# A change to a kernel

A Trainium2 kernel in raw Bass. Each change is traced through the code before it is run; then its result is given, and at the end why.

## The inputs

From the reference program:

~~~python
D_MODEL = 2048
BATCH = 1
SEQ = 256
DEPTH = 1
D_MIX = D_MODEL
D_CONV = D_MIX // 2
CONV_HEADS = 16
D_POOL = D_MIX - D_CONV
POOL_WINDOWS = (2, 4, 8, 16)
N_POOL_GROUPS = len(POOL_WINDOWS)
POOL_GROUP_DIM = D_POOL // N_POOL_GROUPS
CONV_WIDTH = 3
D_IN_PROJ = 3 * D_CONV + D_POOL
D_FF = 4 * D_MODEL
EPS = 1e-6
kernel_name = "hybrid_shortconv_pool_sqrelu_trunk"
_drawn_inputs = setup_inputs
def setup_inputs(seed: int = 0) -> dict:
    key = jax.random.key(seed)
    ks = jax.random.split(key, 12)
    f32 = jnp.float32
    x = jax.random.normal(ks[0], (BATCH, SEQ, D_MODEL), f32)
    w_in = jax.random.normal(ks[1], (DEPTH, D_MODEL, D_IN_PROJ), f32) * D_MODEL ** -0.5
    conv_w = jax.random.normal(ks[2], (DEPTH, CONV_WIDTH, D_CONV), f32) * CONV_WIDTH ** -0.5
    pool_w = jax.random.normal(ks[3], (DEPTH, N_POOL_GROUPS, POOL_GROUP_DIM, POOL_GROUP_DIM), f32) * POOL_GROUP_DIM ** -0.5
    pool_scale = 1.0 + 0.1 * jax.random.normal(ks[4], (DEPTH, D_POOL), f32)
    w_out = jax.random.normal(ks[5], (DEPTH, D_MIX, D_MODEL), f32) * D_MIX ** -0.5
    norm_mix = 1.0 + 0.05 * jax.random.normal(ks[6], (DEPTH, D_MODEL), f32)
    norm_mlp = 1.0 + 0.05 * jax.random.normal(ks[7], (DEPTH, D_MODEL), f32)
    w_up = jax.random.normal(ks[8], (DEPTH, D_MODEL, D_FF), f32) * D_MODEL ** -0.5
    w_down = jax.random.normal(ks[9], (DEPTH, D_FF, D_MODEL), f32) * D_FF ** -0.5
    norm_final = 1.0 + 0.05 * jax.random.normal(ks[10], (D_MODEL,), f32)
    return {"x": x, "w_in": w_in, "conv_w": conv_w, "pool_w": pool_w, "pool_scale": pool_scale,
            "w_out": w_out, "norm_mix": norm_mix, "norm_mlp": norm_mlp, "w_up": w_up,
            "w_down": w_down, "norm_final": norm_final}
def setup_inputs(seed=0):
    import zlib
    import numpy as np
    out = dict(_drawn_inputs(seed))
    spreads = {}
    factors = {}
    for name, (base, spread) in spreads.items():
        noise = np.random.default_rng([zlib.crc32(name.encode()), seed]).standard_normal(out[name].shape)
        drawn = base * np.exp(spread * noise) if base else spread * noise
        out[name] = __import__('jax').numpy.asarray(drawn.astype(out[name].dtype))
    for name, factor in factors.items():
        out[name] = (out[name] * factor).astype(out[name].dtype)
    return out
~~~

## The kernel

This version passes the check below. Parts that the changes do not touch are left out, as marked.

~~~python
import concourse.bass as bass
from concourse import mybir
from contextlib import ExitStack
import numpy as np
D = 2048
S = 256
P = 128
D_CONV = D_POOL = D // 2
WINDOWS = (2, 4, 8, 16)
GROUP = D_POOL // len(WINDOWS)
D_FF = 4 * D
EPS = 1e-6
KT = D // P
NT = 4
BLOCK_COLS = NT * P
CHUNKS = 4
CK = KT // CHUNKS
CHUNK_W = CK * BLOCK_COLS
IN_BLOCKS = (3 * D_CONV + D_POOL) // BLOCK_COLS
OUT_BLOCKS = D // BLOCK_COLS
FIRST_OUT = IN_BLOCKS
W_UP = FIRST_OUT + OUT_BLOCKS
UPS = D_FF // BLOCK_COLS
LEAD = 2
SEVENS = UPS - 1
SLICES = UPS // 2
OUT_UNITS = 2
OUT_ITEMS = 22
FIRST_UP = FIRST_OUT + 6
SKIPPED = CHUNKS * FIRST_UP - CHUNKS * FIRST_OUT - OUT_ITEMS
FIRST_ITEM = CHUNKS * FIRST_UP
PLAINS = 4
PLAIN_OF = ((0, 0), (1, 0), (0, 1), (1, 1))
PLAIN_RAW = (0, 1, 0, 0)
PLAIN_BANK = (0, 2)
# ... lines 36 to 44 left out
            order.append(("s7_t3", d + 1))
        order += [("s5_t1", d), ("up", t, 3), ("a22_t4", d), ("n3_b22", d)]
    d = SEVENS - 1
    return order + [("plain", 0), ("a11_b11", d), ("plain", 1), ("n6_t2", d), ("plain", 2),
                    ("s5_t1", d), ("a12_b21", d), ("n3_b22", d), ("plain", 3), ("a22_t4", d)]
ITEM = {name: FIRST_ITEM + i for i, name in enumerate(item_order())}
def out_order():
    return [(name, o) for o in range(OUT_UNITS)
            for name in ("s7_t3", "a11_b11", "a_n0", "n6_t2", "a12_b21", "a_n1", "s5_t1", "a22_t4",
                         "b_n0", "n3_b22", "b_n1")]
OUT = {name: CHUNKS * FIRST_OUT + i for i, name in enumerate(out_order())}
S7, A11, N6, S5, A12, N3, A22, A21 = range(8)
QUADS = 7
POOL_JOBS = 2
HALVES = S // P
IN_CROSSES = IN_BLOCKS + POOL_JOBS
POOL_AFTER = 6
PAD = max(WINDOWS) // 2
EDGE = max(WINDOWS)
G_MIX, G_MLP = 0, KT
GAINS = 2 * KT
CONV_W = 2 * KT
POOL_SCALE = CONV_W + 3 * (KT // 2)
EDGE_INV = POOL_SCALE + KT // 2
IDENT = EDGE_INV + len(WINDOWS) * EDGE
PARAMS = IDENT + P
X_GROUPS = ((1, 2), (2, 4), (4, 8), (8, 12), (12, KT))
WARM_UP = 10
def turn(n):
    return n if isinstance(n, int) and n < POOL_AFTER else n + POOL_JOBS
def build(nc, x_t, x_rows, w_stream, w_quads, pool_w, params, g_final, out):
    F32, F32R = mybir.dt.float32, mybir.dt.float32r
    ALU, ACT = mybir.AluOpType, mybir.ActivationFunctionType
    ctx = ExitStack()
    with ctx:
        def sb(name, shape, dt=F32):
            return ctx.enter_context(nc.sbuf_tensor(name, shape, dt))
        def sem(name):
            return ctx.enter_context(nc.semaphore(name))
        w_raw = sb("w_raw", [P, CHUNKS, CHUNK_W])
        w_hi = sb("w_hi", [P, CHUNKS, CHUNK_W], F32R)
        w_lo = sb("w_lo", [P, CHUNKS, CHUNK_W], F32R)
        x = sb("x", [P, HALVES, D])
        act_a = sb("act_a", [P, KT, 2 * S], F32R)
        act_b = sb("act_b", [P, KT, 2 * S], F32R)
        mix_mem = sb("mix_mem", [P, (KT // 2) * (PAD + S) + (KT // 2) * (2 + S)])
        win = sb("win", [P, 2, 2, PAD + S])
        cross = sb("cross", [P, NT, S])
        val = sb("val", [P, NT, S])
        first = sb("first", [P, S + PARAMS])
        inv_rms, prm = first[:, 0:S], first[:, S:S + PARAMS]
        ones = sb("ones", [P, P])
        tok = sb("tok", [P, 5, HALVES])
        r_tok = sb("r_tok", [P, HALVES])
        ssq = sb("ssq", [P, HALVES, OUT_BLOCKS])
        ps = ctx.enter_context(nc.psum_tensor("ps", [P, 2 * NT, 2 * S], F32))
# ... lines 101 to 115 left out
        def junk(t):
            return cross[:, 2 * t:2 * t + 2, :]
        def junk_wide(t):
            return act_b[:, 4 * t:4 * t + 4, :]
# ... lines 120 to 128 left out
        raw_loaded = [sem(f"raw_loaded{c}") for c in range(CHUNKS)]
# ... lines 130 to 132 left out
        lo_ready = sem("lo_ready")
# ... lines 134 to 188 left out
        consts_set = sem("consts_set")
# ... lines 190 to 194 left out
        def bank_halves(parity, half):
            return ps[:, NT * parity:NT * parity + NT, half * S:(half + 1) * S]
        def turned_tile(j, i):
            at = S * (i % 2)
            return ps[:, row_bank(j) + i // 2, at:at + S]
        def row_bank(j):
            return NT + 2 * (j % 2)
        def quad_hi_of(g):
            return quads[:, g, :, 0:P]
        def quad_lo_of(g):
            return quads[:, g, :, P:2 * P]
        def quad_count(s, g):
            if s == SLICES - 1:
                return QUADS * s + {S7: 1, A11: 2, A21: 3, A12: 4, A22: 5, N6: 6, S5: 7, N3: 8}[g]
            return QUADS * s + g + 1
        def fold_count(d, term):
            if term == "s7_t3":
                return 1 if d == 0 else fold_count(d - 1, "a12_b21") + 1
            if d + 1 < SEVENS:
                nth = {"a11_b11": 1, "n6_t2": 2, "a12_b21": 3, "s5_t1": 5, "n3_b22": 6, "a22_t4": 7}
            else:
                nth = {"a11_b11": 1, "n6_t2": 2, "s5_t1": 3, "a12_b21": 4, "n3_b22": 5, "a22_t4": 6}
            return 1 + 7 * d + nth[term]
        def up_values(t):
            return val if t % 2 else held
        def x_quad(d, t, n):
            at = BLOCK_COLS * (2 * (d % 2) + n)
            return x[:, t, at:at + BLOCK_COLS]
        def out_folds(o, term):
            return 7 * o + ("s7_t3", "a11_b11", "n6_t2", "a12_b21", "s5_t1", "a22_t4",
                            "n3_b22").index(term) + 1
        def x_done(j):
            return out_folds(j // 2, "n3_b22" if j % 2 else "a22_t4")
        def out_raws(slot, o, nth):
            if slot == 2:
                return FIRST_OUT + o + 1
            return FIRST_OUT + 2 * o + nth + 1
        def lead_raws(t, c):
            return W_UP + t + 1 - (2 if c == 2 else 0)
        def bank_b(d):
            return NT + 1 + d % 2
        def plain_raw(f):
            slot = PLAIN_RAW[f]
            return slot, W_UP + LEAD + 2 * (UPS - LEAD) + PLAIN_RAW[:f].count(slot)
        def x_cols(j):
            return x[:, :, BLOCK_COLS * j:BLOCK_COLS * (j + 1)]
        def hi(a, k0, k1):
            return a[:, k0:k1, 0:S]
        def lo(a, k0, k1):
            return a[:, k0:k1, S:2 * S]
        def col(c):
            return prm[:, c:c + 1]
        def x_tile(k):
            return x_feat[:, k, :] if k else first[:, 0:S]
        def x_group(k):
            return [i for i, (k0, _) in enumerate(X_GROUPS) if k0 == k]
        def piece(k):
            return slice(BLOCK_COLS * (k % CK), BLOCK_COLS * (k % CK + 1))
        def is_last(k):
            return k % CK == CK - 1
        block = ctx.enter_context(nc.Block())
        @block.sync
        def _(sp):
            def load_x(i):
                k0, k1 = X_GROUPS[i]
                sp.dma_start(x_feat[:, k0:k1, :], x_t[:, k0:k1, :]).then_inc(x_loaded[i], 16)
            def load_chunk(n, c):
                sp.wait_ge(lo_ready, 4 * n + (c - 3))
                sp.dma_start(w_raw[:, c, :], w_stream[bass.ds(4 * n + c, 1), :, :]
                             .rearrange("a p w -> (a p) w")).then_inc(raw_loaded[c], 16)
            for k in range(KT):
                for i in x_group(k):
                    load_x(i)
                sp.dma_start(w_raw[:, k // CK, piece(k)], w_stream[k // CK, :, piece(k)])\
                  .then_inc(raw_loaded[k // CK] if is_last(k) else piece_loaded[k], 16)
                if k == 7:
                    sp.dma_start(first[:, S + GAINS:S + PARAMS], params[:, S + GAINS:S + PARAMS])\
                      .then_inc(consts_loaded, 16)
            load_chunk(1, 0)
            load_chunk(1, 1)
            for t in range(HALVES):
                sp.dma_start(x[:, t, :], x_rows[:, t, :]).then_inc(x_rows_loaded[t], 16)
            load_chunk(1, 2)
            load_chunk(1, 3)
            with sp.Fori(2, FIRST_OUT) as n:
                for c in range(CHUNKS):
                    load_chunk(n, c)
            def load_out(to, o, n, c, loaded):
                sp.dma_start(to, w_stream[CHUNKS * (FIRST_OUT + 2 * o + n) + c, :, :]).then_inc(loaded, 16)
            def load_out_raw(slot, o, n, c, before):
                sp.wait_ge(lo_ready, before + 1)
                load_out(w_raw[:, slot, :], o, n, c, raw_loaded[slot])
            last_in = CHUNKS * (FIRST_OUT - 1)
            sp.wait_ge(taps, 6)
            load_out(sums_out[0], 0, 1, 0, out_base_loaded[0])
            load_out_raw(0, 0, 0, 2, last_in)
            load_out_raw(1, 0, 1, 2, last_in + 1)
            load_out_raw(2, 0, 0, 0, last_in + 2)
            load_out_raw(3, 0, 0, 1, last_in + 3)
            load_out_raw(0, 0, 0, 3, OUT["a_n0", 0])
            sp.wait_ge(value_ready, 2)
            load_out(sums_out[1], 1, 1, 0, out_base_loaded[1])
            load_out_raw(3, 0, 1, 1, OUT["a12_b21", 0])
            load_out_raw(1, 0, 1, 3, OUT["a_n1", 0])
            load_out_raw(2, 1, 0, 0, OUT["s5_t1", 0])
            load_out_raw(0, 1, 0, 2, OUT["b_n0", 0])
            load_out_raw(3, 1, 0, 1, OUT["n3_b22", 0])
            load_out_raw(1, 1, 1, 2, OUT["b_n1", 0])
            load_out_raw(0, 1, 0, 3, OUT["a_n0", 1])
            load_out_raw(3, 1, 1, 1, OUT["a12_b21", 1])
            load_out_raw(1, 1, 1, 3, OUT["a_n1", 1])
            def load_lead(t, c, before):
                sp.wait_ge(lo_ready, before + 1)
                sp.dma_start(w_raw[:, c, :], w_stream[CHUNKS * (W_UP + t) + c, :, :])\
                  .then_inc(raw_loaded[c], 16)
            load_lead(0, 2, OUT["s5_t1", 1])
            load_lead(0, 0, OUT["b_n0", 1])
# ... lines 312 to 315 left out
            def load_up(t, c, before):
                sp.wait_ge(lo_ready, before + 1)
                sp.dma_start(w_raw[:, c % 2, :], w_stream[CHUNKS * (W_UP + t) + c, :, :])\
                  .then_inc(raw_loaded[c % 2], 16)
            def load_quad(to, d, n, before, loaded):
                sp.wait_ge(lo_ready, before + 1)
                sp.dma_start(to, w_quads[4 * d + n, :, :]).then_inc(loaded, 16)
            def load_sum_base(d):
                before = ITEM["up", 1, 0] if d < 2 else ITEM["a22_t4", d - 2]
                load_quad(sums[d % 2], d, 1, before, sum_base_loaded[d % 2])
            sp.wait_ge(value_ready, 2)
            load_sum_base(0)
            for t in range(LEAD, UPS):
# ... lines 329 to 331 left out
                load_quad(w_raw[:, 2, :], d, 0, ITEM["up", 1, 2] if lead else ITEM["s5_t1", d - 1],
                          raw_loaded[2])
                load_up(t, 1, ITEM["up", t - 1, 1 if lead else 3])
                if d + 1 < SEVENS:
# ... lines 336 to 341 left out
            def load_plain(f, before):
                slot, _ = plain_raw(f)
                k, n = PLAIN_OF[f]
                load_quad(w_raw[:, slot, :], SEVENS, 2 * k + n, before, raw_loaded[slot])
# ... lines 346 to 349 left out
            load_quad(w_raw[:, 3, :], d, 2, ITEM["n3_b22", d - 1], raw_loaded[3])
            sp.wait_ge(lo_ready, ITEM["a22_t4", SEVENS - 2] + 1)
            sp.dma_start(g_row, g_final[0:1, :].to_broadcast([P, D])).then_inc(g_loaded, 16)
            load_plain(2, ITEM["plain", 0])
            load_quad(w_raw[:, 1, :], d, 3, ITEM["plain", 1], raw_loaded[1])
            load_plain(3, ITEM["plain", 2])
            def store(t, j):
                cols = slice(BLOCK_COLS * j, BLOCK_COLS * (j + 1))
                sp.dma_start(out[:, t, cols], x[:, t, cols]).then_inc(out_stored, 16)
            for t in range(HALVES):
                sp.wait_ge(out_by_dve, 2 * t + 1)
                store(t, 3)
                sp.wait_ge(out_by_act, 2 * t + 1)
                store(t, 2)
                sp.wait_ge(out_by_dve, 2 * t + 2)
                store(t, 1)
                if t == 0:
                    sp.wait_ge(out_by_act, 2)
                    store(0, 0)
            sp.wait_ge(out_stored, 16 * HALVES * OUT_BLOCKS)
        @block.gpsimd
        def _(pool):
            pool.memset(ones[:, :], 1.0).then_inc(consts_set, 1)
            pool.memset(win[:, :, :, 0:PAD], 0.0).then_inc(consts_set, 1)
            pool.wait_ge(x_lo_ready, KT)
            pool.memset(v[:, :, 0:PAD], 0.0).then_inc(v_pads_zero, 1)
            pool.wait_ge(pool_w_ready, 1)
            pool.memset(u[:, :, 0:2], 0.0).then_inc(u_pads_zero, 1)
            def add_out(to, o, n, c, added):
                pool.dma_start(to, w_stream[CHUNKS * (FIRST_OUT + 2 * o + n) + c, :, :],
                               accum_op=ALU.add).then_inc(added, 16)
            def make_out_t3(o):
                pool.wait_ge(out_base_loaded[o], 16)
                add_out(sums_out[o], o, 1, 1, out_t3_added[o])
            def add_later_sums(o):
                pool.wait_ge(lo_ready, OUT["s7_t3", o] + 1)
                add_out(sums_out[o], o, 0, 0, out_t2_added[o])
                pool.wait_ge(lo_ready, OUT["a11_b11", o] + 1)
                add_out(w_raw[:, 2, :], o, 1, 0, out_t1_added[o])
                pool.wait_ge(lo_ready, OUT["n6_t2", o] + 1)
                add_out(sums_out[o], o, 0, 1, out_t4_added[o])
            make_out_t3(0)
# ... lines 392 to 394 left out
            def add_quad(to, d, n, added):
                pool.dma_start(to, w_quads[4 * d + n, :, :], accum_op=ALU.add).then_inc(added, 16)
            def make_t3(d):
                pool.wait_ge(sum_base_loaded[d % 2], 16 * (d // 2 + 1))
                add_quad(sums[d % 2], d, 3, t3_added[d % 2])
            make_t3(0)
            for d in range(SEVENS):
                pool.wait_ge(lo_ready, ITEM["s7_t3", d] + 1)
                add_quad(sums[d % 2], d, 0, t2_added)
                if d + 1 < SEVENS:
                    make_t3(d + 1)
                pool.wait_ge(lo_ready, ITEM["a11_b11", d] + 1)
                add_quad(w_raw[:, 2, :], d, 1, t1_added)
                pool.wait_ge(lo_ready, ITEM["n6_t2", d] + 1)
                add_quad(sums[d % 2], d, 2, t4_added)
        @block.tensor
        def _(pe):
            def by_hi(bank, weights_hi, act, first):
                return pe.matmul(ps[:, bank, :], weights_hi, act, start=first, stop=False)
            def by_lo(bank, weights_lo, act, last):
                return pe.matmul(ps[:, bank, 0:S], weights_lo, act[:, 0:S], start=False, stop=last)
            def hi_of_chunk(src, c, t):
                for k in range(CK):
                    for nt in range(NT):
                        at = BLOCK_COLS * k + P * nt
                        by_hi(NT * (t % 2) + nt, w_hi[:, c, at:at + P], src[:, CK * c + k, :],
                              c == 0 and k == 0)
            def lo_of_chunk(src, c, t):
                for k in range(CK):
                    for nt in range(NT):
                        at = BLOCK_COLS * k + P * nt
                        mm = by_lo(NT * (t % 2) + nt, w_lo[:, c, at:at + P], src[:, CK * c + k, :],
                                   c == CHUNKS - 1 and k == CK - 1)
                return mm
            def pair(bank, weights_hi, weights_lo, act, first, last):
                if last:
                    pe.matmul(ps[:, bank, 0:S], weights_lo, act[:, 0:S], start=False, stop=False)
                mm = pe.matmul(ps[:, bank, :], weights_hi, act, start=first, stop=last)
                if not last:
                    mm = pe.matmul(ps[:, bank, 0:S], weights_lo, act[:, 0:S], start=False, stop=False)
                return mm
            def gemm_block(n, src, half, acts_before=None, norm=None, norm_after=0,
# ... lines 437 to 439 left out
                for c in range(CHUNKS):
# ... lines 441 to 444 left out
                    if norm is not None and c == norm_after // CK:
                        pe.wait_ge(summed, turn(n))
                        spread_norm(norm)
                    pe.wait_ge(lo_ready, 4 * n + (c + 1))
                    lo_of_chunk(src, c, half).then_inc(chunk_used, 1)
                    if turn_after is not None and c == 0:
                        turn_x(turn_after)
            def spread_norm(r):
                pe.wait_ge(diag_ready, HALVES * (r + 1))
                for t in range(HALVES):
                    mm = pe.matmul(ps[:, 0, P * t:P * (t + 1)], ones[:, :], diag[:, t, :],
                                   start=True, stop=True)
                mm.then_inc(spread, 1)
            def turn_x(j):
                pe.wait_ge(summed, turn(FIRST_OUT + j) + 1)
                pe.wait_ge(folded_out, x_done(j))
                pe.wait_ge(consts_loaded, 16)
                if j >= 2:
                    pe.wait_ge(act_ready, 4 + (j - 1))
                for i in range(NT):
                    for t in range(HALVES):
                        at = BLOCK_COLS * j + P * i
                        mm = pe.transpose(turned_tile(j, i)[:, P * t:P * (t + 1)],
                                          x[:, t, at:at + P], prm[:, IDENT:IDENT + P])
                mm.then_inc(turned, 1)
            def pool_job(j):
                pe.wait_ge(diff_act, 2 * j + 2)
                pe.wait_ge(summed, POOL_AFTER + j - 1)
                for g in (2 * j, 2 * j + 1):
                    for dt in range(2):
                        bank = NT * (j % 2) + 2 * (g % 2) + dt
                        for kc in range(2):
                            at = S * kc + P * dt
                            mm = pair(bank, pool_hi[:, g, at:at + P], pool_lo[:, g, at:at + P],
                                      act_b[:, 2 * g + kc, :], kc == 0, kc == 1)
                mm.then_inc(pool_done, 1)
            pe.wait_ge(consts_set, 1)
            for _ in range(WARM_UP):
                pe.matmul(ps[:, 2 * NT - 1, 0:P], ones[:, :], ones[:, :], start=True, stop=True)
            for k in range(KT):
                c = k // CK
                pe.wait_ge(x_lo_ready, k + 1)
                if is_last(k):
                    pe.wait_ge(hi_ready, c + 1)
                else:
                    pe.wait_ge(piece_hi, k - c + 1)
                for nt in range(NT):
                    at = BLOCK_COLS * (k % CK) + P * nt
                    by_hi(nt, w_hi[:, c, at:at + P], act_a[:, k, :], k == 0)
                if is_last(k):
                    pe.wait_ge(lo_ready, c + 1)
                else:
                    pe.wait_ge(piece_lo, k - c + 1)
                for nt in range(NT):
                    at = BLOCK_COLS * (k % CK) + P * nt
                    mm = by_lo(nt, w_lo[:, c, at:at + P], act_a[:, k, :], k == KT - 1)
                if is_last(k):
                    mm.then_inc(chunk_used, 1)
            pe.wait_ge(consts_set, 2)
            gemm_block(1, act_a, 1, norm=0, norm_after=11)
            pe.wait_ge(inv_rms_ready, 1)
            with pe.Fori(1, POOL_AFTER // 2) as i:
                gemm_block(2 * i, act_a, 0, before_pool=True)
                gemm_block(2 * i + 1, act_a, 1, before_pool=True)
            pe.wait_ge(pool_w_ready, 1)
            for j in range(POOL_JOBS):
# ... lines 511 to 513 left out
            def weights_of(of, g, k):
                return of[:, g % 4, BLOCK_COLS * k:BLOCK_COLS * (k + 1)]
            def out_term(which, o, bank, first):
                g = OUT[which, o]
                to = ps[:, bank, :]
                if which in ("a11_b11", "a12_b21", "a22_t4"):
                    tile, t = {"a11_b11": (0, 0), "a12_b21": (CK, 0), "a22_t4": (CK, 1)}[which]
# ... lines 521 to 529 left out
                for k in range(CK):
                    pe.matmul(to, of_hi[k], weights_of(w_hi, g, k),
                              start=first and k == 0, stop=False, skip_group_check=not first)
                    pe.matmul(to, of_lo[k], weights_of(w_hi, g, k),
                              start=False, stop=False, skip_group_check=not first)
                pe.wait_ge(lo_ready, g + 1)
                for k in range(CK):
                    mm = pe.matmul(to, of_hi[k], weights_of(w_lo, g, k),
                                   start=False, stop=k == CK - 1, skip_group_check=not first)
                mm.then_inc(chunk_used, 1)
            def out_plain(which, o):
# ... lines 541 to 546 left out
                for k in range(CK):
                    for at in (0, S):
                        for t in range(HALVES):
                            pe.matmul(ps[:, bank + t, :], act_a[:, tile + k, at + P * t:at + P * (t + 1)],
                                      weights_of(w_hi, g, k), start=not second and k == 0 and at == 0,
                                      stop=False)
                pe.wait_ge(lo_ready, g + 1)
                for k in range(CK):
                    for t in range(HALVES):
# ... lines 556 to 590 left out
            def lead_block(t):
                for c in range(CHUNKS):
# ... lines 593 to 597 left out
                    if t == 1 and c == 1:
                        pe.wait_ge(summed, turn(W_UP) + 1)
                        spread_norm(1)
                    pe.wait_ge(lo_ready, g + 1)
                    lo_of_chunk(act_a, c, t).then_inc(chunk_used, 1)
                    if t == 0 and c < 2:
# ... lines 604 to 608 left out
            def up_chunk(t, c):
# ... lines 610 to 613 left out
                for k in range(CK):
                    for nt in range(NT):
                        at = BLOCK_COLS * k + P * nt
                        by_hi(nt, w_hi[:, g % 4, at:at + P], act_a[:, CK * c + k, :],
                              c == 0 and k == 0)
                pe.wait_ge(lo_ready, g + 1)
                for k in range(CK):
                    for nt in range(NT):
# ... lines 622 to 625 left out
            def term(which, d, quad, bank, first):
# ... lines 627 to 630 left out
                for k in range(CK):
                    pe.matmul(to, quads[:, quad, k, 0:P], weights_of(w_hi, g, k),
                              start=first and k == 0, stop=False, skip_group_check=not first)
                    pe.matmul(to, quads[:, quad, k, P:2 * P], weights_of(w_hi, g, k),
                              start=False, stop=False, skip_group_check=not first)
                pe.wait_ge(lo_ready, g + 1)
                for k in range(CK):
                    mm = pe.matmul(to, quads[:, quad, k, 0:P], weights_of(w_lo, g, k),
# ... lines 639 to 662 left out
            def plain(f, halves, done):
# ... lines 664 to 668 left out
                for k in range(CK):
                    for at in (0, P):
                        for t in halves:
                            pe.matmul(ps[:, bank + t, :], quads[:, of_half[t], k, at:at + P],
                                      weights_of(w_hi, g, k), start=k2 == 0 and k == 0 and at == 0,
                                      stop=False)
                pe.wait_ge(lo_ready, g + 1)
                for k in range(CK):
                    for t in halves:
# ... lines 678 to 703 left out
        def _(act):
            act.dma_start(first[:, 0:S + GAINS], params[:, 0:S + GAINS]).then_inc(params_loaded, 16)
            def split(n, c):
                act.wait_ge(raw_loaded[c], 16 * n + 16)
                if not (isinstance(n, int) and n == 0):
                    act.wait_ge(chunk_used, 4 * n + (c - 3))
                act.activation(w_hi[:, c, :], w_raw[:, c, :], ACT.Copy).then_inc(hi_ready, 1)
            def take_cross(t, parity):
                if not (isinstance(t, int) and t == 0):
                    act.wait_ge(summed, t)
                act.activation(cross[:, :, :], bank_halves(parity, 1), ACT.Copy).then_inc(cross_ready, 1)
            def take_block(n, parity):
                act.wait_ge(chunk_used, 4 * n + 4)
                take_cross(turn(n), parity)
            def section(n, parity):
                for c in range(CHUNKS - 1):
                    split(n, c)
                take_block(n - 1, parity)
                split(n, CHUNKS - 1)
            def square_half(t, j, count):
                act.wait_ge(ssq_ready, count - HALVES)
                act.activation(junk(count % 2), x[:, t, BLOCK_COLS * j:BLOCK_COLS * (j + 1)],
                               ACT.Square, accum_out=ssq[:, t, j:j + 1]).then_inc(ssq_ready, 1)
            def square_rows(j, before):
                for t in range(HALVES):
                    square_half(t, j, before + t + 1)
            def root(r, t0, t1):
                act.wait_ge(mean_ready, r + 1)
                act.activation(tok_root[:, t0:t1], tok_mean[:, t0:t1], ACT.Sqrt)\
                   .then_inc(root_ready, 1)
            def take_spread(r):
                act.wait_ge(spread, r + 1)
                act.activation(inv_rms[:, :], ps[:, 0, 0:S], ACT.Copy).then_inc(inv_rms_ready, 1)
            act.wait_ge(consts_set, 1)
            act.activation(tok_root[:, 0:1], ones[:, 0:1], ACT.Sqrt)
            act.wait_ge(params_loaded, 16)
            for k in range(KT):
                for i in x_group(k):
                    act.wait_ge(x_loaded[i], 16)
                act.activation(act_a[:, k, 0:S], x_tile(k), ACT.Copy, scale=col(G_MIX + k))\
                   .then_inc(x_hi_ready, 1)
                act.wait_ge(raw_loaded[k // CK] if is_last(k) else piece_loaded[k], 16)
                act.activation(w_hi[:, k // CK, piece(k)], w_raw[:, k // CK, piece(k)], ACT.Copy)\
                   .then_inc(hi_ready if is_last(k) else piece_hi, 1)
# ... lines 748 to 759 left out
            def diff(g):
                act.wait_ge(diff_ready, g + 1)
                act.activation(hi(act_b, 2 * g, 2 * g + 2), win[:, g % 2, :, PAD:PAD + S], ACT.Copy)\
                   .then_inc(diff_hi, 1)
# ... lines 764 to 801 left out
            def hi_of(g, raw, inc=1):
                act.wait_ge(chunk_used, g - 3)
                act.activation(w_hi[:, g % 4, :], raw, ACT.Copy).then_inc(hi_ready, inc)
            def combo_split(nth, src):
                act.wait_ge(combo_ready, nth + 1)
                act.activation(quad_hi_of(combos[nth]), src, ACT.Copy).then_inc(combo_hi, 1)
            def conv_hi(j):
                act.wait_ge(value_ready, j + 1)
                act.wait_ge(chunk_used, CHUNKS * (FIRST_OUT - 1) + 3 + j)
                act.activation(hi(act_a, 2 * CK + CK * j, 3 * CK + CK * j), val[:, :, :], ACT.Copy)\
                   .then_inc(act_hi_ready, 1)
            def out_hi(which, o):
                g = OUT[which, o]
                slot, nth = {"a_n0": (0, 0), "b_n0": (0, 1), "a_n1": (1, 0), "b_n1": (1, 1),
                             "a11_b11": (2, 0), "a12_b21": (3, 0), "n3_b22": (3, 1)}[which]
                act.wait_ge(raw_loaded[slot], 16 * out_raws(slot, o, nth))
                last = which == "b_n1" and o == OUT_UNITS - 1
                hi_of(g, w_raw[:, slot, :], 1 + (SKIPPED if last else 0))
            def square_turned(j):
                act.wait_ge(summed, turn(FIRST_OUT + j) + 1)
                act.wait_ge(folded_out, x_done(j))
                square_rows(j, HALVES * (1 + j))
            def turned_hi(j):
                act.wait_ge(turned, j + 1)
                for i in range(NT):
                    a = act.activation(act_a[:, NT * j + i, 0:S], turned_tile(j, i), ACT.Copy,
                                       scale=col(G_MLP + NT * j + i))
                a.then_inc(act_hi_ready, 1)
            def lead_hi(t, c):
                act.wait_ge(raw_loaded[c], 16 * lead_raws(t, c))
                hi_of(ITEM["up", t, c], w_raw[:, c, :])
            combo_split(0, combo_a)
            split(7, 0)
            combo_split(1, combo_b)
            combo_split(2, combo_a)
            combo_split(3, combo_b)
            split(7, 1)
            split(7, 2)
            take_block(6, 0)
            split(7, 3)
            act.wait_ge(out_t3_added[0], 16)
            hi_of(OUT["s7_t3", 0], sums_out[0])
            out_hi("a11_b11", 0)
            conv_hi(0)
            out_hi("a_n0", 0)
            take_block(7, 1)
            act.wait_ge(out_t2_added[0], 16)
            hi_of(OUT["n6_t2", 0], sums_out[0])
            out_hi("a12_b21", 0)
            out_hi("a_n1", 0)
            conv_hi(1)
            act.wait_ge(out_t1_added[0], 16)
            hi_of(OUT["s5_t1", 0], w_raw[:, 2, :])
            act.wait_ge(out_t4_added[0], 16)
            hi_of(OUT["a22_t4", 0], sums_out[0])
            out_hi("b_n0", 0)
            out_hi("n3_b22", 0)
            out_hi("b_n1", 0)
            act.wait_ge(out_t3_added[1], 16)
            hi_of(OUT["s7_t3", 1], sums_out[1])
            square_turned(0)
            out_hi("a11_b11", 1)
            out_hi("a_n0", 1)
            turned_hi(0)
# ... lines 866 to 887 left out
            def up_hi(t, c):
                loads = W_UP + LEAD + 2 * (t - LEAD) + c // 2 + 1
                act.wait_ge(raw_loaded[c % 2], 16 * loads)
                hi_of(ITEM["up", t, c], w_raw[:, c % 2, :])
            def take_up(t):
                act.wait_ge(chunk_used, ITEM["up", t, CHUNKS - 1] + 1)
                if t >= 3:
                    act.wait_ge(quad_ready, quad_count((t - 3) // 2, N3))
                act.wait_ge(summed, turn(W_UP) + t)
                banks = bank_halves(1 if t == 1 else 0, 1)
                act.activation(cross[:, :, :], banks, ACT.Copy).then_inc(cross_ready, 1)
            def square_up(t):
                act.wait_ge(value_ready, 2 + t + 1)
                to = up_values(t)
                act.activation(to[:, :, :], to[:, :, :], ACT.Square).then_inc(squared, 1)
            def quad_hi(s, g, src, used_by=None):
                if s and used_by:
                    act.wait_ge(chunk_used, ITEM[used_by, 2 * s - 1] + 1)
                act.activation(quad_hi_of(g), src, ACT.Copy).then_inc(quad_hi_ready, 1)
# ... lines 907 to 916 left out
            for t in range(LEAD, UPS):
# ... lines 918 to 923 left out
                take_up(t - 1)
                act.wait_ge(raw_loaded[2], 16 * (W_UP - 2 + LEAD + d + 1))
                hi_of(ITEM["a11_b11", d], w_raw[:, 2, :])
                square_up(t - 1)
# ... lines 928 to 937 left out
                if folding:
                    act.wait_ge(squared, t)
                    quad_hi(s, A12, val[:, :, 0:P], "a12_b21")
                act.wait_ge(raw_loaded[3], 16 * (W_UP + LEAD + 2 * d + 1))
                hi_of(ITEM["a12_b21", d], w_raw[:, 3, :])
                if folding:
# ... lines 944 to 958 left out
                hi_of(ITEM["a22_t4", d], sums[d % 2])
                act.wait_ge(raw_loaded[3], 16 * (W_UP + LEAD + 2 * d + 2))
                hi_of(ITEM["n3_b22", d], w_raw[:, 3, :])
            def plain_hi(f):
                slot, loads = plain_raw(f)
                act.wait_ge(raw_loaded[slot], 16 * (loads + 1))
                hi_of(ITEM["plain", f], w_raw[:, slot, :])
            d, last_slice = SEVENS - 1, SLICES - 1
            quad_hi(last_slice, A21, held[:, :, P:S])
            plain_hi(0)
            take_up(UPS - 1)
            act.wait_ge(raw_loaded[2], 16 * (W_UP - 2 + LEAD + d + 1))
            hi_of(ITEM["a11_b11", d], w_raw[:, 2, :])
            square_up(UPS - 1)
# ... lines 973 to 985 left out
            hi_of(ITEM["s5_t1", d], w_raw[:, 2, :])
            act.wait_ge(raw_loaded[3], 16 * (W_UP + LEAD + 2 * d + 1))
            hi_of(ITEM["a12_b21", d], w_raw[:, 3, :])
            before = HALVES * (1 + OUT_BLOCKS)
            act.wait_ge(rows_added, 1)
            square_half(0, 2, before + 1)
            square_half(1, 2, before + 2)
            act.wait_ge(raw_loaded[1], 16 * (W_UP + LEAD + 2 * (UPS - LEAD) + 2))
            hi_of(ITEM["n3_b22", d], w_raw[:, 1, :])
            plain_hi(3)
# ... lines 996 to 1006 left out
            def scale_rows(t):
                act.wait_ge(r_ready, 2 + t + 1)
                act.wait_ge(x_times_g, 2 + t)
                for j in (2, 0):
                    xj = x[:, t, BLOCK_COLS * j:BLOCK_COLS * (j + 1)]
                    act.activation(xj, xj, ACT.Copy, scale=r_tok[:, t:t + 1]).then_inc(out_by_act, 1)
# ... lines 1013 to 1023 left out
        def _(dve):
            def split(n, c):
                dve.wait_ge(hi_ready, 4 * n + (c + 1))
                dve.tensor_tensor(out=w_lo[:, c, :], in0=w_raw[:, c, :],
                                  in1=w_hi[:, c, :].bitcast(F32), op=ALU.subtract)\
                   .then_inc(lo_ready, 1)
            def add_halves(t, parity, crosses):
                dve.wait_ge(cross_ready, crosses)
                dve.tensor_tensor(out=val[:, :, :], in0=bank_halves(parity, 0),
                                  in1=cross[:, :, :], op=ALU.add).then_inc(summed, 1)
                dve.wait_ge(summed, t + 1)
            def section(n, before_last, parity, crosses):
                for c in range(CHUNKS - 1):
                    split(n, c)
                add_halves(turn(n - 1), parity, crosses)
                before_last()
                split(n, CHUNKS - 1)
            def by_token():
                return inv_rms[:, None, :].to_broadcast([P, NT, S])
            def times_inv_rms(count, to):
                dve.tensor_tensor(out=to, in0=val[:, :, :], in1=by_token(), op=ALU.mult)\
                   .then_inc(normed, 1)
                dve.wait_ge(normed, count)
            def conv_lo(j):
                k0 = 2 * CK + CK * j
                dve.wait_ge(value_ready, j + 1)
                dve.wait_ge(act_hi_ready, 3 + j)
                dve.tensor_tensor(out=lo(act_a, k0, k0 + NT), in0=val[:, :, :],
                                  in1=hi(act_a, k0, k0 + NT).bitcast(F32), op=ALU.subtract)\
                   .then_inc(act_ready, 1)
                dve.wait_ge(act_ready, 3 + j)
            def lo_of_scaled(to, src, c):
                return dve.scalar_tensor_tensor(out=to[:, S:2 * S], in0=src, scalar=col(c),
                                                in1=to[:, 0:S].bitcast(F32),
                                                op0=ALU.mult, op1=ALU.subtract)
            def sum_squares(r, t0, t1, first, count):
                dve.wait_ge(ssq_ready, count)
                dve.tensor_reduce(out=tok_sum[:, t0:t1], in_=ssq[:, t0:t1, 0:OUT_BLOCKS],
                                  axis=mybir.AxisListType.X, op=ALU.add).then_inc(ssq_summed, 1)
                dve.wait_ge(ssq_summed, first)
            def token_mean(t0, t1, sums):
                dve.tensor_scalar(tok_mean[:, t0:t1], sums, 1.0 / D, EPS, op0=ALU.mult, op1=ALU.add)\
                   .then_inc(mean_ready, 1)
            def token_rms(r, t0, t1):
                mean, inv, tmp = tok_mean[:, t0:t1], tok_inv[:, t0:t1], tok_tmp[:, t0:t1]
                def step(i, op):
                    op.then_inc(newton, 1)
                    dve.wait_ge(newton, 4 * r + i + 1)
# ... lines 1072 to 1079 left out
            def spread_rms(r):
                token_mean(0, HALVES, ssq[:, :, 0] if r == 0 else tok_sum)
                token_rms(r, 0, HALVES)
                for t in range(HALVES):
                    dve.tensor_scalar(diag[:, t, :], prm[:, IDENT:IDENT + P], r_tok[:, t:t + 1], None,
                                      op0=ALU.mult).then_inc(diag_ready, 1)
            for k in range(KT):
# ... lines 1087 to 1092 left out
                dve.tensor_tensor(out=w_lo[:, k // CK, piece(k)], in0=w_raw[:, k // CK, piece(k)],
                                  in1=w_hi[:, k // CK, piece(k)].bitcast(F32), op=ALU.subtract)\
                   .then_inc(lo_ready if is_last(k) else piece_lo, 1)
            split(1, 0)
            split(1, 1)
# ... lines 1098 to 1104 left out
            def window(op):
                op.then_inc(window_step, 1)
                steps[0] += 1
                dve.wait_ge(window_step, steps[0])
# ... lines 1109 to 1130 left out
            def diff_lo(g):
                d = win[:, g % 2, :, :]
                dve.wait_ge(diff_hi, g + 1)
                dve.tensor_tensor(out=lo(act_b, 2 * g, 2 * g + 2), in0=d[:, :, PAD:PAD + S],
                                  in1=hi(act_b, 2 * g, 2 * g + 2).bitcast(F32), op=ALU.subtract)\
                   .then_inc(diff_act, 1)
                dve.wait_ge(diff_act, g + 1)
            def take_v(j):
                times_inv_rms(j + 1, v[:, NT * j:NT * j + NT, PAD:PAD + S])
            split(2, 0)
            dve.wait_ge(consts_set, 2)
            dve.wait_ge(inv_rms_ready, 1)
            dve.wait_ge(pool_hi_ready, 1)
# ... lines 1144 to 1161 left out
            def c_block(j):
                def go():
                    if j == 0:
                        dve.wait_ge(u_pads_zero, 1)
                    uj = u[:, NT * j:NT * j + NT, 2:2 + S]
                    times_inv_rms(3 + 2 * j, uj)
                    dve.tensor_tensor(out=uj, in0=uj, in1=by_token(), op=ALU.mult)\
                       .then_inc(normed, 1)
                return go
            def take_xt(j):
                uj = u[:, NT * j:NT * j + NT, 2:2 + S]
                dve.tensor_tensor(out=uj, in0=uj, in1=val[:, :, :], op=ALU.mult).then_inc(gated, 1)
                dve.wait_ge(gated, j + 1)
# ... lines 1175 to 1187 left out
            def xt_block(j):
                def go():
                    take_xt(j)
                    convolve(j)
                return go
            def b_block(j):
                def go():
                    times_inv_rms(7 + j, val[:, :, :])
                    dve.tensor_tensor(out=val[:, :, :], in0=val[:, :, :],
                                      in1=conv[:, NT * j:NT * j + NT, PAD:PAD + S], op=ALU.mult)\
                       .then_inc(value_ready, 1)
                return go
# ... lines 1200 to 1220 left out
            convolve(1)
            def lo_of(g, raw, inc=1):
                dve.wait_ge(hi_ready, g + 1)
                dve.tensor_tensor(out=w_lo[:, g % 4, :], in0=raw, in1=w_hi[:, g % 4, :].bitcast(F32),
                                  op=ALU.subtract).then_inc(lo_ready, inc)
            def combo(nth, op):
                op.then_inc(combo_ready, 1)
                dve.wait_ge(combo_ready, nth + 1)
            def combo_low(nth, src):
                dve.wait_ge(combo_hi, nth + 1)
                dve.tensor_tensor(out=quad_lo_of(combos[nth]), in0=src,
                                  in1=quad_hi_of(combos[nth]).bitcast(F32), op=ALU.subtract)\
                   .then_inc(combo_lo, 1)
                dve.wait_ge(combo_lo, nth + 1)
            dve.wait_ge(pool_scaled, 2)
            combo(0, dve.tensor_tensor(out=combo_a, in0=held[:, :, 0:P], in1=held[:, :, P:S],
                                       op=ALU.subtract))
            combo_low(0, combo_a)
            split(7, 0)
            combo(1, dve.tensor_tensor(out=combo_b, in0=cross[:, :, P:S], in1=held[:, :, P:S],
                                       op=ALU.subtract))
            combo(2, dve.scalar_tensor_tensor(out=combo_a, in0=held[:, :, 0:P], scalar=-1.0,
                                              in1=combo_b, op0=ALU.mult, op1=ALU.subtract))
            combo_low(1, combo_b)
            combo_low(2, combo_a)
            combo(3, dve.scalar_tensor_tensor(out=combo_b, in0=combo_a, scalar=-1.0,
                                              in1=cross[:, :, 0:P], op0=ALU.mult, op1=ALU.subtract))
            combo_low(3, combo_b)
            split(7, 1)
            split(7, 2)
            add_halves(turn(6), 0, IN_CROSSES - 1)
            b_block(0)()
            split(7, 3)
            def out_lo(which, o):
                slot = {"a_n0": 0, "b_n0": 0, "a_n1": 1, "b_n1": 1, "a11_b11": 2, "s5_t1": 2,
                        "a12_b21": 3, "n3_b22": 3}[which]
                last = which == "b_n1" and o == OUT_UNITS - 1
                lo_of(OUT[which, o], w_raw[:, slot, :], 1 + (SKIPPED if last else 0))
            def out_sum_lo(which, o):
                lo_of(OUT[which, o], sums_out[o])
            def out_fold(which, o):
                bank, t, n, op = {"s7_t3": (1, 1, 1, ALU.subtract), "a11_b11": (0, 0, 0, ALU.add),
                                  "n6_t2": (0, 1, 0, ALU.add), "a12_b21": (2, 0, 0, ALU.add),
                                  "s5_t1": (0, 1, 1, ALU.subtract), "a22_t4": (1, 1, 0, ALU.add),
                                  "n3_b22": (0, 0, 1, ALU.subtract)}[which]
                dve.wait_ge(chunk_used, OUT[which, o] + 1)
                count = out_folds(o, which)
                if count > 1:
                    dve.wait_ge(folded_out, count - 1)
                to = x_quad(o, t, n)
                dve.tensor_tensor(out=to, in0=to, in1=ps[:, bank, :], op=op).then_inc(folded_out, 1)
            def add_rows(j):
                dve.wait_ge(chunk_used, OUT["b_n1" if j % 2 else "b_n0", j // 2] + 1)
                dve.wait_ge(folded_out, x_done(j))
                dve.tensor_tensor(out=x_cols(j), in0=ps[:, row_bank(j):row_bank(j) + HALVES, :],
                                  in1=x_cols(j), op=ALU.add).then_inc(summed, 1)
                dve.wait_ge(summed, turn(FIRST_OUT + j) + 1)
            def turned_lo(j):
                dve.wait_ge(act_hi_ready, 4 + j + 1)
                for i in range(NT):
                    op = lo_of_scaled(act_a[:, NT * j + i, :], turned_tile(j, i), G_MLP + NT * j + i)
                op.then_inc(act_ready, 1)
            def lead_lo(t, c):
                lo_of(ITEM["up", t, c], w_raw[:, c, :])
# ... lines 1285 to 1340 left out
            def up_lo(t, c):
                lo_of(ITEM["up", t, c], w_raw[:, c % 2, :])
            def add_up(t):
                to = up_values(t)
                dve.wait_ge(cross_ready, IN_CROSSES + t + 1)
                dve.tensor_tensor(out=to[:, :, :], in0=bank_halves(1 if t == 1 else 0, 0),
                                  in1=cross[:, :, :], op=ALU.add).then_inc(summed, 1)
                dve.wait_ge(summed, turn(W_UP) + t + 1)
                dve.wait_ge(inv_rms_ready, 2)
                dve.scalar_tensor_tensor(out=to[:, :, :], in0=to[:, :, :], scalar=0.0, in1=by_token(),
                                         op0=ALU.max, op1=ALU.mult).then_inc(value_ready, 1)
            def quad_lo(s, g, src):
                dve.wait_ge(quad_hi_ready, quad_count(s, g))
                dve.tensor_tensor(out=quad_lo_of(g), in0=src, in1=quad_hi_of(g).bitcast(F32),
                                  op=ALU.subtract).then_inc(quad_ready, 1)
                dve.wait_ge(quad_ready, quad_count(s, g))
            def fold(term, d, bank, t, n, op):
                dve.wait_ge(chunk_used, ITEM[term, d] + 1)
                count = fold_count(d, term)
                if count > 1:
                    dve.wait_ge(folded, count - 1)
                to = x_quad(d, t, n)
                dve.tensor_tensor(out=to, in0=to, in1=ps[:, bank, :], op=op).then_inc(folded, 1)
            parts = [0]
            def made(op):
                op.then_inc(part_ready, 1)
                parts[0] += 1
                dve.wait_ge(part_ready, parts[0])
            def make_s7():
                made(dve.tensor_tensor(out=part_2, in0=held[:, :, 0:P], in1=held[:, :, P:S],
                                       op=ALU.subtract))
# ... lines 1372 to 1431 left out
            def plain_lo(f):
                lo_of(ITEM["plain", f], w_raw[:, plain_raw(f)[0], :])
            before = HALVES * (1 + OUT_BLOCKS)
            def times_g(j, t0, t1, squares):
                dve.wait_ge(ssq_ready, before + squares)
                xj = x[:, t0:t1, BLOCK_COLS * j:BLOCK_COLS * (j + 1)]
                gj = g_row[:, None, BLOCK_COLS * j:BLOCK_COLS * (j + 1)]\
                    .to_broadcast([P, t1 - t0, BLOCK_COLS])
                dve.tensor_tensor(out=xj, in0=xj, in1=gj, op=ALU.mult).then_inc(x_times_g, 1)
            def add_rows_of(j, f, bank):
                dve.wait_ge(chunk_used, ITEM["plain", f] + 1)
                dve.tensor_tensor(out=x_cols(j), in0=ps[:, bank:bank + HALVES, :], in1=x_cols(j),
                                  op=ALU.add).then_inc(rows_added, 1)
# ... lines 1445 to 1480 left out
            def update(t):
                xt = x[:, t, 3 * BLOCK_COLS:D]
                dve.tensor_tensor(out=xt, in0=ps[:, PLAIN_BANK[1] + t, :], in1=xt, op=ALU.add)\
                   .then_inc(half_updated, 1)
            tails = [0]
            def tail_step(op):
                op.then_inc(tail_ready, 1)
                tails[0] += 1
                dve.wait_ge(tail_ready, tails[0])
            def sum_most(t, squares):
                dve.wait_ge(ssq_ready, before + squares)
                tail_step(dve.tensor_reduce(out=tok_sum[:, t:t + 1], in_=ssq[:, t:t + 1, 0:OUT_BLOCKS - 1],
                                            axis=mybir.AxisListType.X, op=ALU.add))
                tail_step(dve.tensor_scalar(tok_sum[:, t:t + 1], tok_sum[:, t:t + 1], 1.0 / D, EPS,
                                            op0=ALU.mult, op1=ALU.add))
            def half_mean(t, squares):
                dve.wait_ge(ssq_ready, before + squares)
                dve.scalar_tensor_tensor(out=tok_mean[:, t:t + 1], in0=ssq[:, t, 3:4], scalar=1.0 / D,
                                         in1=tok_sum[:, t:t + 1], op0=ALU.mult, op1=ALU.add)\
                   .then_inc(mean_ready, 1)
                dve.wait_ge(mean_ready, 2 + t + 1)
            def half_rms(t):
                mean, inv, tmp = tok_mean[:, t:t + 1], tok_inv[:, t:t + 1], tok_tmp[:, t:t + 1]
                half = tok_sum[:, t:t + 1]
                tail_step(dve.tensor_scalar(half, mean, -0.5, None, op0=ALU.mult))
                dve.wait_ge(root_ready, 2 + t + 1)
                tail_step(dve.reciprocal(inv, tok_root[:, t:t + 1]))
                tail_step(dve.scalar_tensor_tensor(out=tmp, in0=inv, scalar=half, in1=inv,
                                                   op0=ALU.mult, op1=ALU.mult))
                dve.scalar_tensor_tensor(out=r_tok[:, t:t + 1], in0=tmp, scalar=1.5, in1=inv,
                                         op0=ALU.add, op1=ALU.mult).then_inc(r_ready, 1)
                dve.wait_ge(r_ready, 2 + t + 1)
            def scale(t, j):
                cols = slice(BLOCK_COLS * j, BLOCK_COLS * (j + 1))
                dve.scalar_tensor_tensor(out=x[:, t, cols], in0=x[:, t, cols],
                                         scalar=r_tok[:, t:t + 1], in1=g_row[:, cols],
                                         op0=ALU.mult, op1=ALU.mult).then_inc(out_by_dve, 1)
# ... lines 1518 to 1534 left out
def blocks_of(w, order):
    w = w.reshape(CHUNKS, CK, P, -1, BLOCK_COLS)[:, :, :, order]
    return w.transpose(3, 0, 2, 1, 4).reshape(len(order) * CHUNKS, P, CHUNK_W)
def kernel(x, w_in, conv_w, pool_w, pool_scale, w_out, norm_mix, norm_mlp, w_up, w_down, norm_final):
# ... lines 1539 to 1543 left out
    def tiles(a):
        return a.reshape(-1, P).T
# ... lines 1546 to 1566 left out
    ins = [nc.dram_tensor(name, a.shape, F32, kind="ExternalInput").ap() for name, a in arrays.items()]
    out = nc.dram_tensor("out", (P, HALVES, D), F32, kind="ExternalOutput").ap()
# ... lines 1569 to 1573 left out
~~~

## The check

Each version is built for the chip and then run in the instruction-level simulator with its race detector on. The run must end, and the outputs must be finite and agree with the reference within bounds. A version can fail by a data race, a semaphore race, a deadlock, NaN or inf, wrong values, a read of memory that it has not written, or a refusal by the build. The simulator fills memory that was never written with NaN and refuses most reads of bytes that still belong to an earlier tile.

## Change 1, to the kernel above

~~~diff
--- before.py
+++ after.py
@@ -262,6 +262,10 @@
                 sp.wait_ge(lo_ready, 4 * n + (c - 3))
                 sp.dma_start(w_raw[:, c, :], w_stream[bass.ds(4 * n + c, 1), :, :]
                              .rearrange("a p w -> (a p) w")).then_inc(raw_loaded[c], 16)
+            def load_pair(n, c):
+                sp.wait_ge(lo_ready, 4 * n + (c + 1 - 3))
+                sp.dma_start(w_raw[:, c:c + 2, :], w_stream[bass.ds(4 * n + c, 2), :, :]
+                             .rearrange("a p w -> p a w")).then_inc(raw_loaded[c], 16)
             for k in range(KT):
                 for i in x_group(k):
                     load_x(i)
@@ -277,8 +281,8 @@
             load_chunk(1, 2)
             load_chunk(1, 3)
             with sp.Fori(2, FIRST_OUT) as n:
-                for c in range(CHUNKS):
-                    load_chunk(n, c)
+                for c in range(0, CHUNKS, 2):
+                    load_pair(n, c)
             def load_out(to, o, n, c, loaded):
                 sp.dma_start(to, w_stream[CHUNKS * (FIRST_OUT + 2 * o + n) + c, :, :]).then_inc(loaded, 16)
             def load_out_raw(slot, o, n, c, before):
@@ -834,8 +838,8 @@
             split(7, 0)
             combo_split(1, combo_b)
             combo_split(2, combo_a)
+            split(7, 1)
             combo_split(3, combo_b)
-            split(7, 1)
             split(7, 2)
             take_block(6, 0)
             split(7, 3)
@@ -1245,8 +1249,8 @@
             combo_low(2, combo_a)
             combo(3, dve.scalar_tensor_tensor(out=combo_b, in0=combo_a, scalar=-1.0,
                                               in1=cross[:, :, 0:P], op0=ALU.mult, op1=ALU.subtract))
+            split(7, 1)
             combo_low(3, combo_b)
-            split(7, 1)
             split(7, 2)
             add_halves(turn(6), 0, IN_CROSSES - 1)
             b_block(0)()
~~~

### Trace

1. Hunks, in order.
   - SP: `load_pair(n, c)` is added. It touches `w_raw[:, c:c + 2, :]`, two rows of `w_stream`, `lo_ready` and `raw_loaded[c]`.
   - SP: the body of `sp.Fori(2, FIRST_OUT)` calls `load_pair` for c = 0 and 2 in place of four `load_chunk` calls.
   - ACT: `split(7, 1)` moves ahead of `combo_split(3, combo_b)`. This touches `w_hi[:, 1, :]`, `hi_ready` and `combo_hi`.
   - DVE: `split(7, 1)` moves ahead of `combo_low(3, combo_b)`. This touches `w_lo[:, 1, :]`, `lo_ready` and `combo_lo`.

2. Is the new operand legal? `CHUNK_W` is 4 * 512 = 2048, so the destination is [128, 2, 2048] fp32. The partition is dim 0 and the later dims step inside its row. The source `w_stream[bass.ds(4 * n + c, 2), :, :]` rearranged `a p w -> p a w` has the same shape, and its outer DRAM dims may be walked in this order. The last dim is a contiguous 8 KiB on both sides. IN_BLOCKS is 4096 / 512 = 8, so n runs 2..7 and the last pair starts at row 30 and covers rows 30 and 31. Both were read before too. Nothing here is out of bounds.

3. Does a pair overwrite chunks still in use? `sp.wait_ge(lo_ready, 4 * n + (c + 1 - 3))` gives 6 for (2, 0). `lo_ready` reaches 5 after DVE `split(1, 0)` and 6 after `split(1, 1)`. Each of those waits `hi_ready`, so the ACT read of the same slot is also over. For (2, 2) the wait is 8, which is met after `split(1, 3)`. For (7, 0) it is 26, which is `split(6, 1)`. The stricter wait covers both slots, so no write-after-read race arises.

4. Who signals slots 1 and 3? The removed `load_chunk` ended in `.then_inc(raw_loaded[c], 16)` for each c in 0..3. `load_pair` ends in `.then_inc(raw_loaded[c], 16)` with c only 0 or 2. The readers did not change: ACT `split` begins with `act.wait_ge(raw_loaded[c], 16 * n + 16)`.

   Count for `raw_loaded[1]`:
   - In the first k loop, k = 7 is `is_last`, which adds 16.
   - `load_chunk(1, 1)` adds 16, for a total of 32.
   - The loop over n adds 0.

   The slot 3 total is likewise 32, from k = 15 and `load_chunk(1, 3)`. A split of block 2 at c = 1 needs 48, and the printed `split(7, 1)` needs 16 * 7 + 16 = 128.

5. Could another increment fill the gap? The printed later ones on `raw_loaded[1]` are `load_out_raw(1, 0, 1, 2, last_in + 1)`, then other `load_out_raw`, lead, up, quad and plain loads. All of them are issued by SP after the Fori. The GpSimd accumulating DMAs add to `out_t1_added` and similar, not to `raw_loaded`. The omitted SP lines 312 to 315 also stand behind the Fori.

6. Does SP get past the Fori?
   - At n = 2 it issues (2, 0) at `lo_ready` 6 and (2, 2) at 8.
   - At n = 3, `load_pair(3, 0)` waits for 10. Printed DVE `split` makes 10 only with (2, 1), after `hi_ready` >= 10, and ACT `split(2, 1)` makes that only after `raw_loaded[1]` >= 48.

   ACT's stretch with block 2 is partly left out, but the printed `section` calls `split(n, c)` for c = 0, 1, 2 and then 3. Independently of it, the printed ACT `split(7, 1)` needs 128. The increments after the Fori start behind `sp.wait_ge(taps, 6)` and `lo_ready` 29, and 29 means `split(7, 0)` is done on DVE. Even if SP reached `load_out_raw(1, 0, 1, 2, last_in + 1)`, which waits `lo_ready` 30, that value is `split(7, 1)` itself. So slot 1 cannot receive its third increment before the split that needs it. Each side waits on the other.

7. A middle trip, n = 5, is never entered. `load_pair(3, 0)` already stands at a wait of 10 with `lo_ready` at 9. PE then also waits, in block 2, for `hi_ready` or `lo_ready` of chunk 1.

8. Is the combo swap a second fault? ACT now runs combo 2, `split(7, 1)`, combo 3. DVE runs `combo(3, …)`, `split(7, 1)`, `combo_low(3, …)`. ACT's `combo_split(3)` needs `combo_ready` 4, made before DVE's split. DVE's split needs `hi_ready` 30, made before ACT's `combo_split(3)`. Then `combo_low(3)` follows `combo_hi` 4. No cycle forms between the two engines, and the order of the `hi_ready` and `lo_ready` increments among splits stays the same.

9. Weighing: the swap and the pair's buffer reuse hold up. The missing signals on slots 1 and 3 hold on every schedule, since the count stays at 32 against a need of 48. The accesses before that point are ordered, so no race is expected to come first. The forecast is a deadlock, with ACT stuck on `raw_loaded[1]` and SP on `lo_ready`.

Verdict before the run: it deadlocks (chance of passing: 2 in 100).

### Result

The version deadlocked.

~~~text
DeadlockException: Deadlock detected!
simulate(): machine quiescent with 48 timeline(s) still parked — deadlock:
  core 0 I-424: parked on SemWait { wait: SyncWait { sync_type: semaphore, id: 159, ant_name: Some("out_base_loaded0"), wait_mode: sem_ge_imm, wait_value: Some(16), wait_reg: None }, receive_overhead_ns: 8 }
  core 0 I-6025: parked on SemWait { wait: SyncWait { sync_type: semaphore, id: 125, ant_name: Some("raw_loaded1"), wait_mode: sem_ge_imm, wait_value: Some(48), wait_reg: None }, receive_overhead_ns: 4 }
  core 0 I-7170: parked on SemWait { wait: SyncWait { sync_type: semaphore, id: 130, ant_name: Some("hi_ready"), wait_mode: sem_ge_imm, wait_value: Some(10), wait_reg: None }, receive_overhead_ns: 7 }
  core 0 I-8586: parked on SemWait { wait: SyncWait { sync_type: semaphore, id: 131, ant_name: Some("lo_ready"), wait_mode: sem_ge_reg, wait_value: None, wait_reg: Some("SP_tmp_91") }, receive_overhead_ns: 0 }
[cut]
~~~

## Trying a fix

Steps 4 to 6 found it: I-6025 is parked on `raw_loaded1` for 48 against 32, while I-7170 needs `hi_ready` 10; the message is cut. Odd splits must wait for the pair's semaphore, and slots 1 and 3 need six missing loads' increments restored before `out_raws` expects 144.

~~~diff
--- before.py
+++ after.py
@@ -284,16 +284,17 @@
                 for c in range(0, CHUNKS, 2):
                     load_pair(n, c)
-            def load_out(to, o, n, c, loaded):
-                sp.dma_start(to, w_stream[CHUNKS * (FIRST_OUT + 2 * o + n) + c, :, :]).then_inc(loaded, 16)
-            def load_out_raw(slot, o, n, c, before):
+            def load_out(to, o, n, c, loaded, loads=1):
+                sp.dma_start(to, w_stream[CHUNKS * (FIRST_OUT + 2 * o + n) + c, :, :])\
+                  .then_inc(loaded, 16 * loads)
+            def load_out_raw(slot, o, n, c, before, loads=1):
                 sp.wait_ge(lo_ready, before + 1)
-                load_out(w_raw[:, slot, :], o, n, c, raw_loaded[slot])
+                load_out(w_raw[:, slot, :], o, n, c, raw_loaded[slot], loads)
             last_in = CHUNKS * (FIRST_OUT - 1)
             sp.wait_ge(taps, 6)
             load_out(sums_out[0], 0, 1, 0, out_base_loaded[0])
             load_out_raw(0, 0, 0, 2, last_in)
-            load_out_raw(1, 0, 1, 2, last_in + 1)
+            load_out_raw(1, 0, 1, 2, last_in + 1, FIRST_OUT - 1)
             load_out_raw(2, 0, 0, 0, last_in + 2)
-            load_out_raw(3, 0, 0, 1, last_in + 3)
+            load_out_raw(3, 0, 0, 1, last_in + 3, FIRST_OUT - 1)
             load_out_raw(0, 0, 0, 3, OUT["a_n0", 0])
             sp.wait_ge(value_ready, 2)
@@ -709,5 +710,7 @@
             act.dma_start(first[:, 0:S + GAINS], params[:, 0:S + GAINS]).then_inc(params_loaded, 16)
             def split(n, c):
-                act.wait_ge(raw_loaded[c], 16 * n + 16)
+                act.wait_ge(raw_loaded[c - c % 2], 16 * n + 16)
+                if c % 2:
+                    act.wait_ge(raw_loaded[c], 32)
                 if not (isinstance(n, int) and n == 0):
                     act.wait_ge(chunk_used, 4 * n + (c - 3))
~~~

Each odd split waits for the pair that filled it, and for its own load in block 1. The first later loads add 16 * 7 to 32, giving the expected 144, which is reached only on completion. Pair reuse stays ordered by `lo_ready`. The Trainium skill's DMA page allows a completion increment that is a larger multiple of 16, but the build or simulator may refuse 112. That is the main risk; a left-out direct wait is a smaller one. Chance of passing: 66 in 100.

The patched version passed the check.

The run confirms that the single DMA per pair passes once its readers and the totals of slots 1 and 3 agree; the patched version was not run on a chip. The patch cures the fault and keeps the pairs and the swap. "Odd splits must wait for the pair's semaphore" is too strong: two DMAs, one signalling each slot's semaphore, could serve too, though they would take back the merge. After block 1 the added wait for 32 is already met.

## Why change 1 failed

The rule comes from the code: a count that a reader waits for has to be supplied on the semaphore it names. `split` waited `act.wait_ge(raw_loaded[c], 16 * n + 16)` for every c. Before the change, the first k loop signalled `raw_loaded[c]` for each slot in block 0, and `load_chunk` did so in blocks 1 to 7; that protected these lines. A chip would be harmed too (not run): the Trainium skill's page on debugging hangs lists an unsatisfiable set of semaphore waits as a cause of kernel hangs.

The trace in hindsight. Step 4 decided it by counting `raw_loaded[1]` and `raw_loaded[3]`, and steps 6 and 7 closed the loop. Those counts hold.

Step 8's swap of `split(7, 1)` with combo 3 stays in the patched version, which settles that the swap is sound under the check. The trace named no second fault, and the passing run showed none.

Step 6 leaned on partly unseen ACT lines for block 2, and said so; the message confirms that such a split was reached there. Step 7's claim about PE rests on the partly hidden `gemm_block`. I-7170 waits for an immediate value, while PE's block 2 runs inside `pe.Fori(1, POOL_AFTER // 2)` with its block number taken from the loop variable, so I-7170 is more likely DVE's `split(2, 1)`, and the printed part of the message does not show PE. Step 5's statement about Pool increments did not mention the left-out Pool lines.

To carry over. When several DMAs that each signalled their own semaphore are merged into one, count every old semaphore against the waits of its readers, from the first trip on and past the loop; a reader that still waits for a lost increment never gets past its wait unless another increment supplies the count.
